# Start-up load order, early start of the first query blocks, and a split gather for the last expert row

A Trainium2 kernel in raw Bass, reviewed for correctness before it was run.

## The reference

~~~python
import jax, jax.numpy as jnp
from jax import lax
import numpy as np
D_MODEL = 1024
BATCH = 1
SEQ = 256
DEPTH = 2
DEC_BATCH = 8
DEC_SEQ = 4
PAST_LEN = 2048
PAGE_SIZE = 128
N_MIXERS = 2
N_A_LAYERS = (DEPTH + 1) // 2
N_B_LAYERS = DEPTH // 2
CHUNK = 128
D_A = 2 * D_MODEL
N_GROUPS_A = 8
D_GROUP_A = D_A // N_GROUPS_A
D_B = D_MODEL
CONV_W = 3
PEER_HEADS = 8
N_KEYS = 128
N_EXPERTS = N_KEYS * N_KEYS
D_QUERY = 256
D_HALF = D_QUERY // 2
TOPK_HALF = 16
TOPK = 16
PEER_BLOCK = 256
EPS = 1e-6
kernel_name = "hybrid_gmlp_shortconv_peer_step"
def rms_norm(x, g):
    xf = x.astype(jnp.float32)
    y = xf * lax.rsqrt(jnp.mean(xf * xf, axis=-1, keepdims=True) + EPS)
    return (y * g.astype(jnp.float32)).astype(x.dtype)
def layer_norm(x, g, b):
    xf = x.astype(jnp.float32)
    mu = jnp.mean(xf, axis=-1, keepdims=True)
    var = jnp.mean(jnp.square(xf - mu), axis=-1, keepdims=True)
    y = (xf - mu) * lax.rsqrt(var + EPS)
    return (y * g.astype(jnp.float32) + b.astype(jnp.float32)).astype(x.dtype)
def chunk_mlp_mixer(x, w_in, ln_g, ln_b, w_s, b_s, w_out):
    bsz, s_len, _ = x.shape
    L = min(s_len, CHUNK)
    C = s_len // L
    z = jax.nn.gelu(x @ w_in)
    u, v = jnp.split(z, 2, axis=-1)
    v = layer_norm(v, ln_g, ln_b)
    mask = jnp.tril(jnp.ones((L, L), dtype=bool))
    ws = jnp.where(mask[None], w_s[:, :L, :L], 0).astype(v.dtype)
    vc = v.reshape(bsz, C, L, N_GROUPS_A, D_GROUP_A)
    bias = jnp.transpose(b_s[:, :L]).astype(v.dtype)
    mixed = jnp.einsum('gij,bcjgd->bcigd', ws, vc) + bias[None, None, :, :, None]
    y = (u * mixed.reshape(bsz, s_len, D_A)) @ w_out
    return y, v
def short_conv_mixer(x, buf, w_in, conv_w, w_out):
    s_len = x.shape[1]
    b_gate, c_gate, h = jnp.split(x @ w_in, 3, axis=-1)
    z = c_gate * h
    zp = jnp.concatenate([buf.astype(z.dtype), z], axis=1)
    conv = sum(conv_w[k] * zp[:, k:k + s_len] for k in range(CONV_W))
    y = (b_gate * conv) @ w_out
    return y, zp[:, s_len:]
def peer_ffn(h, w_query, sub_keys, expert_u, expert_v):
    n_tok = h.shape[0]
    n_blk = -(-n_tok // PEER_BLOCK)
    hp = jnp.pad(h, ((0, n_blk * PEER_BLOCK - n_tok), (0, 0))).reshape(n_blk, PEER_BLOCK, D_MODEL)
    def block(xb):
        q = (xb @ w_query).reshape(PEER_BLOCK, PEER_HEADS, 2, D_HALF)
        s = jnp.einsum('thpd,hpkd->thpk', q.astype(jnp.float32), sub_keys.astype(jnp.float32))
        sv, si = lax.top_k(s, TOPK_HALF)
        cand = sv[:, :, 0, :, None] + sv[:, :, 1, None, :]
        cv, ci = lax.top_k(cand.reshape(PEER_BLOCK, PEER_HEADS, TOPK_HALF * TOPK_HALF), TOPK)
        i1 = jnp.take_along_axis(si[:, :, 0], ci // TOPK_HALF, axis=-1)
        i2 = jnp.take_along_axis(si[:, :, 1], ci % TOPK_HALF, axis=-1)
        idx = i1 * N_KEYS + i2
        g = jax.nn.softmax(cv, axis=-1)
        u_sel = expert_u[idx]
        a = jax.nn.gelu(jnp.einsum('thkd,td->thk', u_sel, xb))
        return jnp.einsum('thk,thkd->td', g.astype(a.dtype) * a, expert_v[idx])
    out = lax.map(block, hp)
    return out.reshape(n_blk * PEER_BLOCK, D_MODEL)[:n_tok]
def setup_inputs(seed: int = 0) -> dict:
    key = jax.random.key(seed)
    ks = jax.random.split(key, 20)
    f32 = jnp.float32
    nrm = lambda k, shape, scale: jax.random.normal(k, shape, f32) * scale
    return {
        "x_prompt": nrm(ks[0], (BATCH, SEQ, D_MODEL), 1.0),
        "x_sample": nrm(ks[1], (DEC_BATCH, DEC_SEQ, D_MODEL), 1.0),
        "state_conv": nrm(ks[2], (N_B_LAYERS, DEC_BATCH, CONV_W - 1, D_B), 0.5),
        "norm_mix": 1.0 + nrm(ks[3], (DEPTH, D_MODEL), 0.02),
        "norm_ffn": 1.0 + nrm(ks[4], (DEPTH, D_MODEL), 0.02),
        "norm_final": 1.0 + nrm(ks[5], (D_MODEL,), 0.02),
        "a_w_in": nrm(ks[6], (N_A_LAYERS, D_MODEL, 2 * D_A), D_MODEL ** -0.5),
        "a_ln_g": 1.0 + nrm(ks[7], (N_A_LAYERS, D_A), 0.02),
        "a_ln_b": nrm(ks[8], (N_A_LAYERS, D_A), 0.02),
        "a_w_s": nrm(ks[9], (N_A_LAYERS, N_GROUPS_A, CHUNK, CHUNK), CHUNK ** -0.5),
        "a_b_s": 1.0 + nrm(ks[10], (N_A_LAYERS, N_GROUPS_A, CHUNK), 0.02),
        "a_w_out": nrm(ks[11], (N_A_LAYERS, D_A, D_MODEL), D_A ** -0.5),
        "b_w_in": nrm(ks[12], (N_B_LAYERS, D_MODEL, 3 * D_B), D_MODEL ** -0.5),
        "b_conv_w": nrm(ks[13], (N_B_LAYERS, CONV_W, D_B), CONV_W ** -0.5),
        "b_w_out": nrm(ks[14], (N_B_LAYERS, D_B, D_MODEL), D_B ** -0.5),
        "peer_w_query": nrm(ks[15], (DEPTH, D_MODEL, PEER_HEADS * D_QUERY), D_MODEL ** -0.5),
        "peer_sub_keys": nrm(ks[16], (DEPTH, PEER_HEADS, 2, N_KEYS, D_HALF), D_HALF ** -0.5),
        "peer_expert_u": nrm(ks[17], (DEPTH, N_EXPERTS, D_MODEL), D_MODEL ** -0.5),
        "peer_expert_v": nrm(ks[18], (DEPTH, N_EXPERTS, D_MODEL), 0.5 * PEER_HEADS ** -0.5),
    }
def reference(x_prompt, x_sample, state_conv, norm_mix, norm_ffn, norm_final,
              a_w_in, a_ln_g, a_ln_b, a_w_s, a_b_s, a_w_out,
              b_w_in, b_conv_w, b_w_out,
              peer_w_query, peer_sub_keys, peer_expert_u, peer_expert_v):
    xp, xs = x_prompt, x_sample
    n_prompt_tok = BATCH * SEQ
    v_rows_sample, conv_prompt, conv_sample = [], [], []
    for i in range(DEPTH):
        j = i // N_MIXERS
        hp = rms_norm(xp, norm_mix[i])
        hs = rms_norm(xs, norm_mix[i])
        if i % N_MIXERS == 0:
            yp, _ = chunk_mlp_mixer(hp, a_w_in[j], a_ln_g[j], a_ln_b[j], a_w_s[j], a_b_s[j], a_w_out[j])
            ys, vs = chunk_mlp_mixer(hs, a_w_in[j], a_ln_g[j], a_ln_b[j], a_w_s[j], a_b_s[j], a_w_out[j])
            v_rows_sample.append(vs)
        else:
            zero_buf = jnp.zeros((BATCH, CONV_W - 1, D_B), hp.dtype)
            yp, bp = short_conv_mixer(hp, zero_buf, b_w_in[j], b_conv_w[j], b_w_out[j])
            ys, bs = short_conv_mixer(hs, state_conv[j], b_w_in[j], b_conv_w[j], b_w_out[j])
            conv_prompt.append(bp)
            conv_sample.append(bs)
        xp = xp + yp
        xs = xs + ys
        tok = jnp.concatenate([rms_norm(xp, norm_ffn[i]).reshape(-1, D_MODEL),
                               rms_norm(xs, norm_ffn[i]).reshape(-1, D_MODEL)], axis=0)
        f = peer_ffn(tok, peer_w_query[i], peer_sub_keys[i], peer_expert_u[i], peer_expert_v[i])
        xp = xp + f[:n_prompt_tok].reshape(xp.shape)
        xs = xs + f[n_prompt_tok:].reshape(xs.shape)
    y_prompt = rms_norm(xp, norm_final)
    y_sample = rms_norm(xs, norm_final)
    return (y_prompt, y_sample, jnp.stack(v_rows_sample), jnp.stack(conv_prompt), jnp.stack(conv_sample))
_drawn_inputs = setup_inputs
def setup_inputs(seed=0):
    import zlib
    import numpy as np
    out = dict(_drawn_inputs(seed))
    spreads = {}
    factors = {'norm_ffn': 3.031, 'norm_final': 7.282, 'a_ln_g': 2.82, 'a_ln_b': 4.316}
    for name, (base, spread) in spreads.items():
        noise = np.random.default_rng([zlib.crc32(name.encode()), seed]).standard_normal(out[name].shape)
        drawn = base * np.exp(spread * noise) if base else spread * noise
        out[name] = __import__('jax').numpy.asarray(drawn.astype(out[name].dtype))
    for name, factor in factors.items():
        out[name] = (out[name] * factor).astype(out[name].dtype)
    return out
~~~

## The kernel before

This version passed the check below.

Parts that the change does not touch are left out, as marked.

~~~python
from contextlib import ExitStack
import numpy as np
import concourse.bass as bass
from concourse import mybir
F32 = mybir.dt.float32
U32 = mybir.dt.uint32
ALU = mybir.AluOpType
ACT = mybir.ActivationFunctionType
AX_X = mybir.AxisListType.X
P = 128
D = 1024
KD = D // P
DA = 2 * D
KA = DA // P
LAYERS = 2
NT = 3
ROWS = [128, 128, 32]
COL = [0, 128, 256]
LCOL = [0, 0, 128]
TOK = 288
PASSES = [(0, (0,)), (0, (1, 2)), (1, (0,)), (1, (1, 2))]
WIDTH = [128, 160, 128, 160]
MAXW = max(WIDTH)
SB, SS = 8, 4
HEADS, NKEYS, TOPK = 8, 128, 16
HP = 2 * HEADS
EXPERTS = NKEYS * NKEYS
GROUPS = 8
EPS = 1e-6
FOLD = P // 32
FHEADS = HEADS // FOLD
NEG = -3.0e38
WCOLS = 256
WRING = 3
LAYER_CHUNKS = [
# ... lines 36 to 42 left out
CHUNKS = LAYER_CHUNKS[0] + LAYER_CHUNKS[1]
LAYER_CHUNK0 = [0, len(LAYER_CHUNKS[0])]
PASS_CHUNK0 = [sum(len(LAYER_CHUNKS[l]) for l, _ in PASSES[:n]) for n in range(len(PASSES) + 1)]
KEPT = [(1, 5, 9, 12, 14, 29, 30, 31), (0, 2, 4, 6, 8, 10, 13, 15, 18)]
LATE_B = 8
LATE_AT = {15: 8, 23: 12}
LATE_CHUNKS = {16 + b // 2: b // 2 - LATE_B // 2 for b in range(LATE_B, HP, 2)}
KEEP = len(KEPT[0])
GAIN_ROW, LN_ROW = {("mix", 0): 0, ("ffn", 0): 1, ("mix", 1): 2, ("ffn", 1): 3, ("final", 1): 4}, 5
RING = 7
DIAGS = 4
TILE_ITEMS = [HEADS * TOPK, HEADS * TOPK, FHEADS * TOPK]
ITEMS = [(l, t, i) for l in range(LAYERS) for t in range(NT) for i in range(TILE_ITEMS[t])]
ITEM0 = {(l, t): ITEMS.index((l, t, 0)) for l in range(LAYERS) for t in range(NT)}
LAST = {lt: n + TILE_ITEMS[lt[1]] - 1 for lt, n in ITEM0.items()}
# ... lines 58 to 85 left out
HOME, USES = plan_homes()
# ... lines 87 to 105 left out
SCORES = plan_scores()
# ... lines 107 to 241 left out
PARTS = [0.45, 0.65, 0.65, 0.45, 0.65, 0.5, 0.4, 0.5, 0.5, 0.4, 0.5, 0.6, 0.7, 0.7, 1.0]
SCANNED, SCORED, PICKED = 4, 11, len(PARTS) - 1
# ... lines 244 to 262 left out
ENGINES = ("DVE", "ACT", "PE")
BANKS = 6
READ = {"xT": "xT read", "v": "v read", "u": "u read", "bch": "bch read", "q": "q read", "s": "s read",
# ... lines 266 to 277 left out
ROOM = {
# ... lines 279 to 365 left out
PLAN, TURN, TURNS = plan_steps()
TURNS = max(TURNS, len(ITEMS) + 2)
def planned(engine, kinds):
    return [k for p in range(-1, TURNS) for k in PLAN[engine].get(p, []) if k[0] in kinds]
ROOTS = [(k[1], k[2], k[3]) if k[0] == "nstat" else ("ln", 0, k[1]) for k in planned("DVE", ("nstat", "lnstat"))]
ROUTES = [k[1:4] for k in planned("DVE", ("route",)) if k[4] == PICKED]
EXPS = [h for k in planned("ACT", ("exp",)) for h in ((k[1], k[2], k[3] + j) for j in range(dict(calls_of(*k[1:3]))[k[3]]))]
FORM = {r: g for g, r in READ.items() if r not in ("gate", "add", "napply", "lnrow", "qapply", "rscale")}
PE_STEPS = tuple(READ)
# ... lines 375 to 402 left out
G = plan_groups()
QUARTERS = [(k[0][:2], *k[1:]) for k in planned("ACT", ("vq read", "oq read"))]
# ... lines 405 to 423 left out
CHUNK_AFTER = plan_chunks()
def trunk(nc, x_tok, w_chunks, rows, ln_gain, ln_bias, w_s, b_s, conv_w, conv_state, sub_keys,
          expert_uv, gains_c, ident_c, iota_c, fold_c, tril_c, smask_c, ws2_c,
          y_tok, v_rows, conv_prompt, conv_sample):
    with ExitStack() as ctx:
        def sb(name, shape, dt=F32):
            return ctx.enter_context(nc.sbuf_tensor(name, shape, dt))
        def sem(name):
            return ctx.enter_context(nc.semaphore(name))
# ... lines 433 to 451 left out
        state = sb("state", [P, KD, SB, 2])
        cpn = sb("cpn", [P, KD, 2])
        csn = state
        stats = sb("stats", [P, 4, 6])
        mv = sb("mv", [P, NT, 2])
        root = sb("root", [P, NT])
        rstd = sb("rstd", [P, NT])
        msq = sb("msq", [P, NT])
        warm = sb("warm", [1, 1])
        msq4 = sb("msq4", [P, NT, 4])
        idx = [sb(f"idx{t}", [P, TILE_ITEMS[t]], U32) for t in range(NT)]
        gate = [sb(f"gate{t}", [P, TILE_ITEMS[t]]) for t in range(NT)]
        esum = [sb(f"esum{t}", [P, HEADS]) for t in range(NT)]
        erec = esum
        a_raw = sb("a_raw", [P, TOPK])
        a_gelu = sb("a_gelu", [P, TOPK])
        wgt = sb("wgt", [P, TOPK])
        diag = sb("diag", [P, DIAGS, 64])
        twin = sb("twin", [P, 64])
        turned = sb("turned", [P, 512])
        quarters = turned[:, :]
        x2q = keys[:, 0:2, :].rearrange("p a b -> p (a b)")
        yq, squares = turned[:, 0:256], turned[:, 256:512]
        eps = sb("eps", [P, 1])
        pick = sb("pick", [P, 4 * TOPK, TOPK])
# ... lines 477 to 503 left out
        psum = ctx.enter_context(nc.psum_tensor("psum", [P, 8 * 512], F32))
        acc = psum[:, BANKS * 512:8 * 512]
        def bank(key, n=512, rows=P, at=0):
            b = G[key][1]
            return psum[0:rows, b * 512 + at:b * 512 + at + n]
# ... lines 509 to 518 left out
        kept_landed = [sem(f"kept_landed{c}") for c in range(KEEP)]
        arena_landed, late_landed = sem("arena_landed"), sem("late_landed")
        part_used = sem("part_used")
        group_done = sem("group_done")
        vector_read, scalar_read = sem("vector_read"), sem("scalar_read")
        step = sem("step")
        xn2_spread = sem("xn2_spread")
        root_asked, root_taken = sem("root_asked"), sem("root_taken")
        ln_done, ws_ready = sem("ln_done"), sem("ws_ready")
        hastened = sem("hastened")
        scanned, scored, routed, exp_done = sem("scanned"), sem("scored"), sem("routed"), sem("exp_done")
        uv_landed = [sem(f"uv_landed{r}") for r in range(RING)]
        dotted, gelu_done, weighed = sem("dotted"), sem("gelu_done"), sem("weighed")
        twin_ready, normalised = sem("twin_ready"), sem("normalised")
        diag_ready = sem("diag_ready")
        v_tensor, acc_read = sem("v_tensor"), sem("acc_read")
        acc_turned = sem("acc_turned")
        x2_quartered, quarter_stat = sem("x2_quartered"), sem("quarter_stat")
        conv_ready = sem("conv_ready")
        v_rows_out, conv_out, y_out = sem("v_rows_out"), sem("conv_out"), sem("y_out")
        N_CONST = 9
        block = ctx.enter_context(nc.Block())
        def wait_group(e, key):
            e.wait_ge(group_done, G[key][0])
        def wait_norm(e, which, l, t, j=1):
            if (which, l, t) == ("ffn", 0, 0):
# ... lines 545 to 565 left out
        def _(sp):
            def load_chunk(n):
                l = 0 if n < PASS_CHUNK0[2] else 1
                c = n - max(p for p in PASS_CHUNK0 if p <= n)
# ... lines 570 to 573 left out
                if HOME[n] == ("arena", 0):
                    wait_group(sp, ("mix", 0, GROUPS - 1))
                if HOME[n] == ("late", 0):
                    wait_group(sp, ("mix", 1, GROUPS - 1))
                if HOME[n] == ("kept", 0) and l == 1:
                    wait_group(sp, ("mix", 1, GROUPS - 1))
                    sp.wait_ge(v_rows_out, 16)
                if HOME[n] in (("slot", 0), ("slot", 1)):
                    sp.wait_ge(ln_done, 2)
                if USES[HOME[n]][0] != n:
                    wait_unused(sp, USES[HOME[n]][USES[HOME[n]].index(n) - 1])
                place, landed = place_of(n)
                sp.dma_start(place, w_chunks[LAYER_CHUNK0[l] + c]).then_inc(landed, 16)
            sp.dma_start(x[0][:, 0:512], x_tok[0:P, 0:512]).then_inc(half_landed, 16)
            sp.dma_start(x[0][:, 512:D], x_tok[0:P, 512:D]).then_inc(x_landed[0], 16)
            place, landed = place_of(0)
            for q, done in ((1, quarter_landed[1]), (2, quarter_landed[2]), (3, landed)):
                s = slice(2 * q, 2 * q + 2)
                sp.dma_start(place[:, s, :], w_chunks[0][:, s, :]).then_inc(done, 16)
            place, landed = place_of(1)
            for s, done in ((slice(0, KD // 2), second_landed), (slice(KD // 2, KD), landed)):
                sp.dma_start(place[:, s, :], w_chunks[1][:, s, :]).then_inc(done, 16)
            for n in range(2, PASS_CHUNK0[2]):
                load_chunk(n)
                if 18 <= n < 20:
                    half = slice((n - 18) * HEADS, (n - 17) * HEADS)
                    sp.dma_start(keys[:, half, :], sub_keys[0][:, half, :]).then_inc(keys_landed, 16)
            wait_group(sp, ("s", 0, 2, 0, HP))
            sp.dma_start(keys[:, :, :], sub_keys[1]).then_inc(keys_landed, 16)
            for n in range(PASS_CHUNK0[2], PASS_CHUNK0[3]):
                load_chunk(n)
            late_chunks = {6: (20, 21), 10: (22, 23)}
            for c in range(PASS_CHUNK0[4] - PASS_CHUNK0[3]):
                for early in late_chunks.get(c, ()):
                    load_chunk(PASS_CHUNK0[3] + early)
                if c not in LATE_CHUNKS:
                    load_chunk(PASS_CHUNK0[3] + c)
            for t in range(2):
                wait_norm(sp, "final", 1, t)
                sp.dma_start(y_tok[COL[t]:COL[t] + ROWS[t], :], xn[t][0:ROWS[t], :]).then_inc(y_out, 16)
            sp.wait_ge(vector_read, G["gq", 1, 2][3])
            for q in (0, 1):
                sp.dma_start(y_tok[COL[2]:TOK, 256 * q:256 * (q + 1)], yq[32 * q:32 * q + 32, :]).then_inc(y_out, 16)
            sp.wait_ge(y_out, 16 * (2 + 4))
        @block.gpsimd
        def _(pool):
            wait_group(pool, ("v", 1, 0))
            for row in range(2):
                pool.dma_start(ln_full[:, row, :], (ln_gain, ln_bias)[row].partition_broadcast(P)
                               ).then_inc(ln_landed, 16)
            wait_group(pool, ("v", 4, 0))
            for dst, src in (
                (tril[:, :], tril_c), (wsm[:, :, :], w_s), (smask[:, :, :], smask_c), (ws2[:, :, :], ws2_c),
                (bias[:, :], b_s), (iota[:, :], iota_c), (fold[:, :], fold_c),
                (convw[:, :, :], conv_w), (state[:, :, :, :], conv_state),
            ):
                pool.dma_start(dst, src).then_inc(const_landed, 16)
            pool.dma_start(all_biases, b_s[0:GROUPS, :].rearrange("a b -> (a b)").partition_broadcast(P)
                           ).then_inc(bias_landed, 16)
            wait_group(pool, ("v", 7, 0))
            pool.dma_start(ffn_gain, rows[GAIN_ROW["ffn", 0]].partition_broadcast(P)).then_inc(ffn_gain_landed, 16)
            for t in (1, 2):
                pool.dma_start(x[t][0:ROWS[t], :], x_tok[COL[t]:COL[t] + ROWS[t], :]).then_inc(x_landed[t], 16)
            pool.dma_start(table, rows).then_inc(rows_landed, 16)
            for n, (l, t, i) in enumerate(ITEMS):
                if n < TOPK:
                    if n < 2:
                        pool.wait_ge(hastened, n + 1)
                    elif n == 8:
                        pool.wait_ge(routed, 1)
                elif i % TOPK == 0 and (l, t, i // TOPK) in ROUTES:
                    pool.wait_ge(routed, ROUTES.index((l, t, i // TOPK)) + 1)
                if ("slot", n) in USES:
                    wait_unused(pool, USES["slot", n][-1])
                if n >= RING:
                    pool.wait_ge(v_tensor, n - RING + 1)
                pool.indirect_dma_start(
                    uvring[:, n % RING, :], None, expert_uv,
                    bass.IndirectOffsetOnAxis(ap=idx[t][:, i:i + 1], axis=0),
                ).then_inc(uv_landed[n % RING], 16)
        @block.tensor
        def _(pe):
            def open_group(key):
                before = G[key][4]
                if before is not None:
                    pe.wait_ge(scalar_read if G[before][2] == "scalar" else vector_read, G[before][3])
            def scalar_has_read(key):
                pe.wait_ge(scalar_read, G[key][3])
            def chunk(n, c):
                m = PASS_CHUNK0[n] + c
                place, landed = place_of(m)
# ... lines 665 to 668 left out
                else:
                    loads = USES[HOME[m]].index(m) + 1
                pe.wait_ge(landed, 16 * loads)
                return place
            def row_of(r, cols):
                pe.wait_ge(ident_landed, 16)
                pe.wait_ge(rows_landed, 16)
                return ident[64:P, 64 + r:65 + r].to_broadcast([64, P]), table[:, cols]
            def weigh(n):
                l, t, _ = ITEMS[n]
                first, last, row = n == ITEM0[l, t], n == LAST[l, t], uvring[:, n % RING, :]
                if first and n:
                    pe.wait_ge(acc_read, list(LAST).index((l, t)))
                pe.wait_ge(diag_ready, n + 1)
                if t == 2:
                    for q in range(4):
                        mm = nc.tensor.matmul(acc[32 * q:32 * q + 32, 0:256], diag[:, n % DIAGS, 0:32],
                                              row[:, D + 256 * q:D + 256 * (q + 1)], start=first, stop=last)
                else:
                    for c in range(2):
                        for i in range(2):
                            j = i if c == 0 else 1 - i
                            mm = nc.tensor.matmul(acc[64 * j:64 * j + 64, 512 * i:512 * (i + 1)],
                                                  diag[64 * i:64 * i + 64, n % DIAGS, :],
                                                  row[64 * i:64 * i + 64, D + 512 * c:D + 512 * (c + 1)],
                                                  start=first, stop=last)
                mm.then_inc(v_tensor, 1)
            def blocks(n, name, b, act, cols):
                w = chunk(n, {"u": 8, "bch": 0, "q": 24 if n < 2 else 16}[name] + b // 2)
                key, j = (name, n, b), b % 2
                open_group(key)
                for k in range(KD):
                    mm = nc.tensor.matmul(bank(key, WIDTH[n]), w[:, k, j * P:(j + 1) * P], act[:, k, 0:cols],
                                          start=(k == 0), stop=(k == KD - 1))
                mm.then_inc(group_done, 1)
            def quarter_sums(key, at, act, w, start, stop):
                b0 = G[key][1] * 512 + at
                for kk in (0, 2, 4, 6, 1, 3, 5, 7):
                    f = 32 * (kk // 2)
                    mm = nc.tensor.matmul(psum[f:f + 32, b0:b0 + WCOLS], act[:, kk, :], w[:, kk, :],
                                          start=start and kk % 2 == 0, stop=stop and kk % 2 == 1)
                return mm
            def do(k):
                kind = k[0]
                if kind == "xT":
                    _, l, which, t, j = k
                    pe.wait_ge(ident_landed, 16)
                    if (l, t) == (0, 0):
                        if which == "ffn":
                            pe.wait_ge(vector_read, G["out", 0, j, 0][3])
                        elif j % 2 == 0:
                            pe.wait_ge((half_landed, x_landed[0])[j // 2], 16)
                        open_group(k)
                        for m in range(2):
                            c = (2 * j + m) * P
                            mm = nc.tensor.transpose(bank(k, P, at=m * P), x[0][:, c:c + P], ident[:, :])
                        mm.then_inc(group_done, 1)
                        return
                    wait_norm(pe, which, l, t, j)
                    open_group(k)
                    r = ROWS[t]
                    for m in range(4):
                        c = (4 * j + m) * P
                        mm = nc.tensor.transpose(bank(k, r, at=m * P), xn[t][0:r, c:c + P], ident[0:r, 0:r])
                    mm.then_inc(group_done, 1)
                elif kind == "v":
                    _, c, t = k
# ... lines 736 to 740 left out
                    for kk in range(KD):
                        if c == 0 and n == 0 and kk % 2 == 0:
                            scalar_has_read(("xT", 0, "mix", 0, kk // 2))
                            if kk < 6:
                                pe.wait_ge(quarter_landed[kk // 2], 16)
                        if c == 1 and n == 0 and kk == 0:
                            pe.wait_ge(second_landed, 16)
                        if n == 0 and (c, kk) in ((0, 6), (1, KD // 2)):
                            chunk(n, c)
                        mm = nc.tensor.matmul(bank(k, WCOLS, ROWS[t]), (xT if t else raw_T)[:, kk, 0:ROWS[t]],
                                              w[:, kk, :], start=(kk == 0), stop=(kk == KD - 1))
                    mm.then_inc(group_done, 1)
                elif kind == "vq":
                    _, c = k
# ... lines 755 to 759 left out
                    mm = quarter_sums(("vq", c // 2), c % 2 * WCOLS, xT[:, :, P:MAXW], w, True, True)
                    mm.then_inc(group_done if c % 2 else part_used, 1)
                elif kind == "oq":
                    _, l, c, h = k
# ... lines 764 to 767 left out
                    mm = quarter_sums(("oq", l, c), 0, act, w, h == 0, h == 1 - l)
                    mm.then_inc(group_done if h == 1 - l else part_used, 1)
                elif kind in ("vf", "of"):
                    from_ = ("vq" if kind == "vf" else "oq", *k[1:])
# ... lines 772 to 774 left out
                    nc.tensor.matmul(bank(k, cols, 32), fold[:, :], quarters[:, 0:cols], start=True, stop=True
                                     ).then_inc(group_done, 1)
                elif kind == "u":
                    _, n, b = k
                    if n == 0 and b == 0:
                        pe.wait_ge(vector_read, G["rr", 0][3])
                    blocks(n, "u", b, xT, WIDTH[n])
                elif kind == "rr":
                    open_group(k)
                    pe.wait_ge(rstd_ready, 1)
                    nc.tensor.matmul(bank(k, P), rstd[:, 0:1].to_broadcast([P, P]), ident[:, :], start=True, stop=True
                                     ).then_inc(group_done, 1)
                elif kind in ("gb", "lnb"):
                    if kind == "gb":
# ... lines 789 to 792 left out
                    matrix, values = row_of(r, slice(j * 512, (j + 1) * 512))
                    nc.tensor.matmul(bank(k), matrix, values, start=True, stop=True).then_inc(group_done, 1)
                elif kind == "gq":
                    open_group(k)
                    b0 = G[k][1] * 512
                    for q in range(4):
                        matrix, values = row_of(GAIN_ROW["final", 1], slice(256 * q, 256 * (q + 1)))
                        mm = nc.tensor.matmul(psum[32 * q:32 * q + 32, b0:b0 + 256],
                                              matrix[:, 0:32], values, start=True, stop=True)
                    mm.then_inc(group_done, 1)
                elif kind == "qsum":
                    open_group(k)
                    pe.wait_ge(quarter_stat, 1)
                    b0 = G[k][1] * 512
                    for q in range(4):
                        mm = nc.tensor.matmul(psum[32 * q:32 * q + 32, b0:b0 + 1], fold[:, :], msq[:, 2:3],
                                              start=True, stop=True)
                    mm.then_inc(group_done, 1)
                elif kind == "bch":
                    _, n, b = k
# ... lines 813 to 815 left out
                elif kind == "mix":
                    _, n, g = k
                    tiles = PASSES[n][1]
                    if g == 0:
                        pe.wait_ge(ws_ready, 1)
                        pe.wait_ge(const_landed, 16 * N_CONST)
                        if n == 0:
                            pe.wait_ge(ln_done, 2)
                        else:
                            pe.wait_ge(vector_read, G["lnb", 3, 1][3])
                    open_group(k)
                    both = bank(k, 2 * MAXW).rearrange("p (b t) -> p b t", t=MAXW)
                    for t in tiles:
# ... lines 829 to 835 left out
                        for j in range(2):
                            b = 2 * g + j
                            mm = nc.tensor.matmul(both[:, j, cols], v[t][0:r, b * P:(b + 1) * P], m,
                                                  start=(n == 0), stop=(n == 0 or j == 1))
                    mm.then_inc(group_done, 1)
                elif kind == "out":
                    _, l, c, h, t = k
# ... lines 843 to 846 left out
                    if c == 0:
                        if l == 0:
                            pe.wait_ge(vector_read, G["mix", n, 4 * h + 3][3])
                        else:
                            pe.wait_ge(vector_read, G["bch", n, 3 * KD - 1][3])
                    if h == 0:
                        open_group(key)
                    for kk in range(KD):
                        mm = nc.tensor.matmul(bank(key, WCOLS, ROWS[t]),
                                              act[:, h * KD + kk, LCOL[t]:LCOL[t] + ROWS[t]], w[:, kk, :],
                                              start=(h == 0 and kk == 0), stop=(h == last and kk == KD - 1))
                    if h == last:
                        mm.then_inc(group_done, 1)
                    elif n == 0:
                        mm.then_inc(part_used, 1)
                elif kind == "q":
                    _, n, b = k
                    if b == 0:
                        scalar_has_read(("xT", n // 2, "ffn", PASSES[n][1][-1], 1 if n else 3))
                    blocks(n, "q", b, lateT if n == 2 else xT, WIDTH[n])
                elif kind == "s":
                    _, l, t, first, count = k
                    n = 2 * l + (t > 0)
                    pe.wait_ge(keys_landed, 16 * (l + 2))
                    scalar_has_read(("q", n, first + count - 1))
                    open_group(k)
                    if t < 2:
                        for m in range(count):
                            hp = first + m
                            query = lateq[:, hp % 4, :] if n == 2 and hp >= LATE_B else qT[:, hp, 0:P]
                            mm = nc.tensor.matmul(bank(k, NKEYS, P, at=m * NKEYS), query, keys[:, hp, :],
                                                  start=True, stop=True)
                    else:
                        b0 = G[k][1] * 512
                        for f in range(FOLD):
                            for m in range(2 * FHEADS):
                                hp = 2 * FHEADS * f + m
                                mm = nc.tensor.matmul(
                                    psum[32 * f:32 * f + 32, b0 + m * NKEYS:b0 + (m + 1) * NKEYS],
                                    qT[:, hp, P:MAXW], keys[:, hp, :], start=True, stop=True)
                    mm.then_inc(group_done, 1)
            def keep_busy(tile, count, at):
                for _ in range(count):
                    nc.tensor.matmul(at, tile[:, :], tile[:, :], start=True, stop=True)
            pe.wait_ge(step, 1)
            keep_busy(zeros, 6, acc[:, 0:P])
            for p in range(-1, TURNS):
# ... lines 894 to 905 left out
        def _(act):
            summed, turns = [], []
            def read(key, out, func, n, rows=P, scale=1.0):
                wait_group(act, key)
                nc.scalar.activation(out, bank(key, n, rows), func, scale=scale).then_inc(scalar_read, 1)
            def do(k):
                kind = k[0]
# ... lines 913 to 920 left out
                elif kind == "xT read":
# ... lines 922 to 924 left out
                    if (l, t) == (0, 0):
                        act.wait_ge(gains_landed, 16)
                        for m in range(2):
                            to = (raw_T if which == "mix" else xT)[:, 2 * j + m, 0:P]
                            done = nc.scalar.mul(to, bank(key, P, at=m * P), gains[:, GAIN_ROW[which, 0], 2 * j + m:2 * j + m + 1])
                        done.then_inc(scalar_read, 1)
                        return
                    src = bank(key).rearrange("p (a b) -> p a b", b=P)[:, :, 0:ROWS[t]]
                    to = lateT if (l, which, t) == (1, "ffn", 0) else xT
                    nc.scalar.copy(to[:, 4 * j:4 * j + 4, LCOL[t]:LCOL[t] + ROWS[t]], src).then_inc(scalar_read, 1)
                elif kind == "v read":
                    _, c, t = k
                    if c == 0 and t == 1:
                        wait_unused(act, PASS_CHUNK0[1])
                    if c == 0 and t == 0:
                        act.wait_ge(rstd_ready, 1)
# ... lines 941 to 964 left out
                elif kind == "s read":
# ... lines 966 to 971 left out
                    if (l, t) == (0, 0):
                        act.wait_ge(rstd_ready, 2)
                        nc.scalar.mul(scores[:, slot, at:at + count, :].rearrange("p a b -> p (a b)"),
                                      bank(key, count * NKEYS), rstd[:, 0:1]).then_inc(scalar_read, 1)
                        return
                    nc.scalar.copy(scores[:, slot, :, :].rearrange("p a b -> p (a b)"), bank(key)).then_inc(scalar_read, 1)
                elif kind == "v rows":
                    act.wait_ge(vector_read, G["lnb", 3, 1][3])
                    act.dma_start(v_rows, v[2][0:32, :]).then_inc(v_rows_out, 16)
                elif kind == "spread":
                    _, l = k
                    wait_norm(act, "ffn", l, 2)
                    for f in range(1, FOLD):
                        nc.scalar.copy(xn[2][32 * f:32 * f + 32, :], xn[2][0:32, :]).then_inc(xn2_spread, 1)
                elif kind == "x2q":
                    act.wait_ge(vector_read, G["of", 1, 3][3])
                    act.wait_ge(acc_read, 3)
                    wait_group(act, ("s", 1, 2, 0, HP))
                    for q in range(4):
                        done = nc.scalar.copy(x2q[32 * q:32 * q + 32, :], x[2][0:32, 256 * q:256 * (q + 1)])
                    done.then_inc(x2_quartered, 1)
                elif kind == "qroot":
                    wait_group(act, ("qsum", 1, 2))
# ... lines 995 to 1024 left out
            def turn_sum(l, t):
                if t == 2:
                    turns.append((l, t))
                    return
                act.wait_ge(v_tensor, LAST[l, t] + 1)
                if turns:
                    act.wait_ge(acc_read, len(turns))
# ... lines 1032 to 1058 left out
        def _(dve):
            steps = [0]
            def did(instruction):
                steps[0] += 1
                instruction.then_inc(step, 1)
                return steps[0]
            def after(n):
                dve.wait_ge(step, n)
            def take_root(t):
# ... lines 1068 to 1083 left out
            def route(l, t, i, part):
                V = nc.vector
                H = dict(calls_of(l, t))[i]
# ... lines 1087 to 1198 left out
            def do(k):
# ... lines 1200 to 1223 left out
                elif kind == "first norm":
                    dve.wait_ge(ffn_gain_landed, 16)
                    dve.wait_ge(rstd_ready, 2)
                    nc.vector.scalar_tensor_tensor(out=xn[0][:, :], in0=x[0][:, :], scalar=rstd[:, 0:1], in1=ffn_gain,
                                                   op0=ALU.mult, op1=ALU.mult).then_inc(first_normed, 1)
                    dve.wait_ge(first_normed, 1)
                elif kind == "napply":
# ... lines 1231 to 1236 left out
                    for t in tiles:
# ... lines 1238 to 1241 left out
                        if t != tiles[-1]:
                            did(done)
                    done.then_inc(vector_read, 1)
                elif kind == "lnstat":
                    _, t = k
# ... lines 1247 to 1254 left out
                elif kind == "lnapply":
# ... lines 1256 to 1263 left out
                    nc.vector.scalar_tensor_tensor(out=v[t][:, cols], in0=v[t][:, cols],
                                                   scalar=rstd[:, t:t + 1], in1=ln_full[:, 1, cols],
                                                   op0=ALU.mult, op1=ALU.add).then_inc(ln_done, 1)
                elif kind == "lnrow":
                    _, q, a = k
# ... lines 1269 to 1276 left out
                    for t in (1, 2):
# ... lines 1278 to 1282 left out
                        if t == 1:
                            did(done)
                    done.then_inc(vector_read, 1)
                elif kind == "gate":
                    _, n, g = k
                    w = WIDTH[n]
                    wait_group(dve, ("mix", n, g))
                    dve.wait_ge(scalar_read, G["u", n, 2 * g + 1][3])
                    m = bank(("mix", n, g), 2 * MAXW).rearrange("p (b t) -> p b t", t=MAXW)
# ... lines 1292 to 1296 left out
                    nc.vector.tensor_tensor(uT[:, 2 * g:2 * g + 2, 0:w], uT[:, 2 * g:2 * g + 2, 0:w], m[:, :, 0:w],
                                            ALU.mult).then_inc(vector_read, 1)
                elif kind == "conv z":
                    _, n, c = k
# ... lines 1301 to 1308 left out
                    for j in range(2):
# ... lines 1310 to 1315 left out
                        if j == 0:
                            did(done)
                    done.then_inc(vector_read, 1)
                    after(steps[0])
                    dve.wait_ge(vector_read, G["bch", n, 6 * c + 3][3])
# ... lines 1321 to 1340 left out
                elif kind == "conv gate":
# ... lines 1342 to 1344 left out
                    for j in range(2):
# ... lines 1346 to 1348 left out
                        if j == 0:
                            did(done)
                    done.then_inc(vector_read, 1)
                    if n == 3 and c == 3:
                        dve.drain().then_inc(conv_ready, 1)
# ... lines 1354 to 1363 left out
                elif kind == "qstat":
                    dve.wait_ge(x2_quartered, 1)
                    dve.wait_ge(v_tensor, LAST[1, 2] + 1)
                    after(did(nc.vector.tensor_tensor(x2q, x2q, acc[:, 0:256], ALU.add)))
                    nc.vector.scalar_tensor_tensor(
                        out=squares, in0=x2q, scalar=1.0 / D, in1=x2q, op0=ALU.mult, op1=ALU.mult,
                        accum_out=msq[:, 2:3]).then_inc(quarter_stat, 1)
                elif kind == "qapply":
# ... lines 1372 to 1374 left out
                    nc.vector.scalar_tensor_tensor(
                        out=yq, in0=x2q, scalar=rstd[:, 2:3], in1=bank(("gq", 1, 2), 256),
                        op0=ALU.mult, op1=ALU.mult).then_inc(vector_read, 1)
                elif kind == "route":
                    route(*k[1:])
                elif kind == "recip":
                    _, l, t, i = k
                    H = dict(calls_of(l, t))[i]
# ... lines 1383 to 1385 left out
                    nc.vector.tensor_tensor(g, g, erec[t][:, i:i + H].unsqueeze(2).to_broadcast([P, H, TOPK]),
                                            ALU.mult).then_inc(normalised, 1)
            def dot(n):
                _, t, i = ITEMS[n]
                slot, c = n % RING, n % TOPK
                dve.wait_ge(uv_landed[slot], 16 * (n // RING + 1))
                nc.vector.scalar_tensor_tensor(
                    out=uvring[:, slot, 0:D], in0=uvring[:, slot, 0:D], scalar=1.0, in1=xn[t][:, :],
                    op0=ALU.mult, op1=ALU.mult, accum_out=a_raw[:, c:c + 1]).then_inc(dotted, 1)
            def add_sum(l, t):
                dve.wait_ge(v_tensor, LAST[l, t] + 1)
                if t == 2:
                    for q in range(4):
# ... lines 1399 to 1403 left out
                else:
# ... lines 1405 to 1409 left out
                    done = nc.vector.tensor_tensor(x[t][:, 512:D], x[t][:, 512:D], turned[:, :], ALU.add)
                done.then_inc(acc_read, 1)
                after(steps[0])
                dve.wait_ge(acc_read, list(LAST).index((l, t)) + 1)
            did(nc.vector.memset(zeros[:, :], 0.0))
            did(nc.vector.memset(eps[:, :], EPS))
# ... lines 1416 to 1423 left out
            for p in range(TURNS):
                if p in ITEM0.values():
                    l, t, _ = ITEMS[p]
                    wait_norm(dve, "ffn", l, t)
                    if t == 2:
                        dve.wait_ge(xn2_spread, (FOLD - 1) * (l + 1))
                if p < len(ITEMS):
                    dot(p)
                for lt, end in LAST.items():
                    if p == end + 2 and lt != (1, 2):
                        add_sum(*lt)
                for k in PLAN["DVE"].get(p, []):
                    do(k)
_OUTS = {"y_tok": (TOK, D), "v_rows": (32, DA), "conv_prompt": (P, KD, 2), "conv_sample": (P, KD, SB, 2)}
def kernel(x_prompt, x_sample, state_conv, norm_mix, norm_ffn, norm_final,
           a_w_in, a_ln_g, a_ln_b, a_w_s, a_b_s, a_w_out,
           b_w_in, b_conv_w, b_w_out,
           peer_w_query, peer_sub_keys, peer_expert_u, peer_expert_v):
    import concourse.bacc as bacc
    from concourse.bass_utils import run_bass_kernel_spmd
    matrices = {"a_in": a_w_in[0], "a_out": a_w_out[0], "wq0": peer_w_query[0], "wq1": peer_w_query[1],
                "b_in": b_w_in[0], "b_out": b_w_out[0]}
    rows = np.arange(P)
    a = {
        "x_tok": np.concatenate([np.asarray(x_prompt).reshape(-1, D), np.asarray(x_sample).reshape(-1, D)]),
        "w_chunks": np.stack([np.asarray(matrices[m])[r:r + D, c:c + WCOLS].reshape(KD, P, WCOLS).transpose(1, 0, 2)
# ... lines 1450 to 1456 left out
        "ws2_c": np.tile(np.asarray(a_w_s)[0].transpose(2, 0, 1)[0:SS, :, 0:SS], (SB, 1, 1)),
# ... lines 1458 to 1465 left out
        "iota_c": np.tile(np.arange(TOPK, dtype=np.float32), (P, 1)),
# ... lines 1467 to 1473 left out
    for name, arr in a.items():
        arrays[name + "_dram"] = arr = np.ascontiguousarray(arr)
        aps[name] = nc.dram_tensor(name + "_dram", arr.shape, mybir.dt.from_np(arr.dtype), kind="ExternalInput").ap()
    for name, shape in _OUTS.items():
        aps[name] = nc.dram_tensor(name + "_dram", shape, F32, kind="ExternalOutput").ap()
# ... lines 1479 to 1486 left out
~~~

## The change

The change shortens the head and the tail of the kernel. At the head, constants, later token tiles and sub-keys are loaded later, and weight chunks 26 to 36 are issued in an order that avoids waiting on a busy home. The first two query blocks also begin accumulating on the two ready k-slices before the last transpose of tile 0. At the tail, the last expert row is fetched as two half-row gathers with doubled indices, so its dot product can start when the `u` half lands while the `v` half is still in flight.

~~~diff
--- before.py
+++ after.py
@@ -460,8 +460,9 @@
         warm = sb("warm", [1, 1])
         msq4 = sb("msq4", [P, NT, 4])
         idx = [sb(f"idx{t}", [P, TILE_ITEMS[t]], U32) for t in range(NT)]
         gate = [sb(f"gate{t}", [P, TILE_ITEMS[t]]) for t in range(NT)]
+        halves = sb("halves", [P, 2], U32)
         esum = [sb(f"esum{t}", [P, HEADS]) for t in range(NT)]
         erec = esum
         a_raw = sb("a_raw", [P, TOPK])
         a_gelu = sb("a_gelu", [P, TOPK])
@@ -527,8 +528,9 @@
         ln_done, ws_ready = sem("ln_done"), sem("ws_ready")
         hastened = sem("hastened")
         scanned, scored, routed, exp_done = sem("scanned"), sem("scored"), sem("routed"), sem("exp_done")
         uv_landed = [sem(f"uv_landed{r}") for r in range(RING)]
+        halves_ready, v_landed = sem("halves_ready"), sem("v_landed")
         dotted, gelu_done, weighed = sem("dotted"), sem("gelu_done"), sem("weighed")
         twin_ready, normalised = sem("twin_ready"), sem("normalised")
         diag_ready = sem("diag_ready")
         v_tensor, acc_read = sem("v_tensor"), sem("acc_read")
@@ -592,13 +594,16 @@
                 sp.dma_start(place[:, s, :], w_chunks[0][:, s, :]).then_inc(done, 16)
             place, landed = place_of(1)
             for s, done in ((slice(0, KD // 2), second_landed), (slice(KD // 2, KD), landed)):
                 sp.dma_start(place[:, s, :], w_chunks[1][:, s, :]).then_inc(done, 16)
-            for n in range(2, PASS_CHUNK0[2]):
+            for n in range(2, 26):
                 load_chunk(n)
-                if 18 <= n < 20:
-                    half = slice((n - 18) * HEADS, (n - 17) * HEADS)
-                    sp.dma_start(keys[:, half, :], sub_keys[0][:, half, :]).then_inc(keys_landed, 16)
+            for half in (slice(0, HEADS), slice(HEADS, HP)):
+                sp.dma_start(keys[:, half, :], sub_keys[0][:, half, :]).then_inc(keys_landed, 16)
+            for n in (29, 32, 30, 31, 26, 34, 35, 36, 27, 28):
+                load_chunk(n)
+            for n in range(37, PASS_CHUNK0[2]):
+                load_chunk(n)
             wait_group(sp, ("s", 0, 2, 0, HP))
             sp.dma_start(keys[:, :, :], sub_keys[1]).then_inc(keys_landed, 16)
             for n in range(PASS_CHUNK0[2], PASS_CHUNK0[3]):
                 load_chunk(n)
@@ -616,22 +621,22 @@
                 sp.dma_start(y_tok[COL[2]:TOK, 256 * q:256 * (q + 1)], yq[32 * q:32 * q + 32, :]).then_inc(y_out, 16)
             sp.wait_ge(y_out, 16 * (2 + 4))
         @block.gpsimd
         def _(pool):
-            wait_group(pool, ("v", 1, 0))
+            wait_group(pool, ("v", 4, 0))
             for row in range(2):
                 pool.dma_start(ln_full[:, row, :], (ln_gain, ln_bias)[row].partition_broadcast(P)
                                ).then_inc(ln_landed, 16)
-            wait_group(pool, ("v", 4, 0))
+            wait_group(pool, ("v", 6, 0))
             for dst, src in (
                 (tril[:, :], tril_c), (wsm[:, :, :], w_s), (smask[:, :, :], smask_c), (ws2[:, :, :], ws2_c),
                 (bias[:, :], b_s), (iota[:, :], iota_c), (fold[:, :], fold_c),
                 (convw[:, :, :], conv_w), (state[:, :, :, :], conv_state),
             ):
                 pool.dma_start(dst, src).then_inc(const_landed, 16)
             pool.dma_start(all_biases, b_s[0:GROUPS, :].rearrange("a b -> (a b)").partition_broadcast(P)
                            ).then_inc(bias_landed, 16)
-            wait_group(pool, ("v", 7, 0))
+            wait_group(pool, ("mix", 0, GROUPS - 1))
             pool.dma_start(ffn_gain, rows[GAIN_ROW["ffn", 0]].partition_broadcast(P)).then_inc(ffn_gain_landed, 16)
             for t in (1, 2):
                 pool.dma_start(x[t][0:ROWS[t], :], x_tok[COL[t]:COL[t] + ROWS[t], :]).then_inc(x_landed[t], 16)
             pool.dma_start(table, rows).then_inc(rows_landed, 16)
@@ -646,8 +651,17 @@
                 if ("slot", n) in USES:
                     wait_unused(pool, USES["slot", n][-1])
                 if n >= RING:
                     pool.wait_ge(v_tensor, n - RING + 1)
+                if n == LAST[1, 2]:
+                    pool.wait_ge(halves_ready, 1)
+                    for h, done in ((0, uv_landed[n % RING]), (1, v_landed)):
+                        pool.indirect_dma_start(
+                            uvring[:, n % RING, h * D:(h + 1) * D], None,
+                            expert_uv.rearrange("e (h d) -> (e h) d", h=2),
+                            bass.IndirectOffsetOnAxis(ap=halves[:, h:h + 1], axis=0),
+                        ).then_inc(done, 16)
+                    continue
                 pool.indirect_dma_start(
                     uvring[:, n % RING, :], None, expert_uv,
                     bass.IndirectOffsetOnAxis(ap=idx[t][:, i:i + 1], axis=0),
                 ).then_inc(uv_landed[n % RING], 16)
@@ -679,8 +693,10 @@
                 first, last, row = n == ITEM0[l, t], n == LAST[l, t], uvring[:, n % RING, :]
                 if first and n:
                     pe.wait_ge(acc_read, list(LAST).index((l, t)))
                 pe.wait_ge(diag_ready, n + 1)
+                if n == LAST[1, 2]:
+                    pe.wait_ge(v_landed, 16)
                 if t == 2:
                     for q in range(4):
                         mm = nc.tensor.matmul(acc[32 * q:32 * q + 32, 0:256], diag[:, n % DIAGS, 0:32],
                                               row[:, D + 256 * q:D + 256 * (q + 1)], start=first, stop=last)
@@ -700,8 +716,16 @@
                 for k in range(KD):
                     mm = nc.tensor.matmul(bank(key, WIDTH[n]), w[:, k, j * P:(j + 1) * P], act[:, k, 0:cols],
                                           start=(k == 0), stop=(k == KD - 1))
                 mm.then_inc(group_done, 1)
+            def first_queries(b, ks):
+                w = chunk(0, 24)
+                for k in ks:
+                    if k % 2 == 0:
+                        scalar_has_read(("xT", 0, "ffn", 0, k // 2))
+                    mm = nc.tensor.matmul(bank(("q", 0, b), P), w[:, k, b * P:(b + 1) * P], xT[:, k, 0:P],
+                                          start=(k == 0), stop=(k == KD - 1))
+                return mm
             def quarter_sums(key, at, act, w, start, stop):
                 b0 = G[key][1] * 512 + at
                 for kk in (0, 2, 4, 6, 1, 3, 5, 7):
                     f = 32 * (kk // 2)
@@ -713,8 +737,12 @@
                 if kind == "xT":
                     _, l, which, t, j = k
                     pe.wait_ge(ident_landed, 16)
                     if (l, t) == (0, 0):
+                        if which == "ffn" and j == 3:
+                            for b in range(2):
+                                open_group(("q", 0, b))
+                                first_queries(b, range(0, 2))
                         if which == "ffn":
                             pe.wait_ge(vector_read, G["out", 0, j, 0][3])
                         elif j % 2 == 0:
                             pe.wait_ge((half_landed, x_landed[0])[j // 2], 16)
@@ -860,10 +888,13 @@
                     elif n == 0:
                         mm.then_inc(part_used, 1)
                 elif kind == "q":
                     _, n, b = k
+                    if n == 0 and b < 2:
+                        first_queries(b, range(2, KD)).then_inc(group_done, 1)
+                        return
                     if b == 0:
-                        scalar_has_read(("xT", n // 2, "ffn", PASSES[n][1][-1], 1 if n else 3))
+                        scalar_has_read(("xT", n // 2, "ffn", PASSES[n][1][-1], 1))
                     blocks(n, "q", b, lateT if n == 2 else xT, WIDTH[n])
                 elif kind == "s":
                     _, l, t, first, count = k
                     n = 2 * l + (t > 0)
@@ -1433,8 +1464,17 @@
                     if p == end + 2 and lt != (1, 2):
                         add_sum(*lt)
                 for k in PLAN["DVE"].get(p, []):
                     do(k)
+                if p == TURN["route", 1, 2, 0, PICKED]:
+                    last_idx = idx[2][:, TILE_ITEMS[2] - 1:TILE_ITEMS[2]]
+                    after(did(nc.vector.tensor_copy(cposf[:, 0:1], last_idx)))
+                    for h in range(2):
+                        done = nc.vector.tensor_scalar(halves[:, h:h + 1], cposf[:, 0:1], 2.0, float(h),
+                                                       ALU.mult, ALU.add)
+                        if h == 0:
+                            did(done)
+                    done.then_inc(halves_ready, 1)
 _OUTS = {"y_tok": (TOK, D), "v_rows": (32, DA), "conv_prompt": (P, KD, 2), "conv_sample": (P, KD, SB, 2)}
 def kernel(x_prompt, x_sample, state_conv, norm_mix, norm_ffn, norm_final,
            a_w_in, a_ln_g, a_ln_b, a_w_s, a_b_s, a_w_out,
            b_w_in, b_conv_w, b_w_out,
~~~

## The check

The check is the build for the chip, then a run in the instruction-level simulator with its race detector on. The run must end, and the outputs must be finite and agree with the reference within bounds. The ways it can end:

A. it passes
B. a data race: two accesses to the same memory (SBUF, PSUM or DRAM) that nothing orders, a PSUM bank conflict among them
C. a semaphore race: a wait that different increments can meet, or an increment or clear that is not ordered with a wait and can change what the wait sees
D. deadlock or hang: instructions wait on each other for ever, whether the build finds the cycle, the simulator stops, or the run times out
E. NaN or inf turns up in an output or on the way
F. wrong values: finite, but they differ from the reference by more than the check allows
G. a read of memory that was never written or still holds another tile's data, or an access out of bounds
H. the build refuses the kernel: no space, an operand or instruction that the hardware rules do not allow, or a check of the builder such as low-precision accumulation
I. the chip stops the program with an error

## The review, before the run

**Split gather, destinations and semaphores.** The two transfers write disjoint halves, `uvring[:, n % RING, h * D:(h + 1) * D]`. Both come after `pool.wait_ge(v_tensor, n - RING + 1)`, so the slot's former item has been multiplied by PE, and its dot came before that through `diag_ready`.
- The `u` half adds 16 to `uv_landed[n % RING]`, as the whole row did. The wait `16 * (n // RING + 1)` in `dot` still counts correctly.
- The `v` half adds 16 to `v_landed`, a semaphore with one producer. PE waits for 16 before reading `row[:, D + 256 * q:...]`.
- `dot` writes only `0:D` in place, so it does not touch the half still landing.

**Split gather, indices.** `"e (h d) -> (e h) d"` with h=2 makes row 2e the `u` half and row 2e+1 the `v` half. With both layers in one table the largest index is 2*32767+1 = 65535, which is exact in fp32 and in the U32 output.

**`halves`.** DVE writes column 0, then column 1, and only the second instruction increments `halves_ready`. The kernel already relies on in-order completion this way in `conv gate` and `napply`. The add comes from one place and Pool waits for 1. The copy into `cposf` is followed by `after(did(...))`, so the two `tensor_scalar` reads are ordered.

**Least trusted place.** `nc.vector.tensor_copy(cposf[:, 0:1], last_idx)` reads `idx[2]`, which the PICKED part of `route` wrote on the same engine. The Trainium skill ("VectorE: DVE Perf Modes") says program order alone does not make such a read safe. The kernel agrees: `first norm` waits on its own `first_normed`.
- No `dve.wait_ge(routed, ...)` stands in the new block.
- It is safe if `route` ends in a wait or drain, or if a later step of that turn supplies one. The end of `route` is not shown.
- The same lines assume that call 0 of tile (1, 2) covers both heads. `FHEADS` is 2 and `pick` has room for two heads, so that is likely.

**Early queries.** `first_queries(b, range(0, 2))` opens with k=0 and `start=True`. The q step finishes k=2..7 with `stop=True` and one `group_done` increment, at the old position in PE order, so every count in `G` stays valid.
- Reads of `xT` are covered by `scalar_has_read(("xT", 0, "ffn", 0, k // 2))` at each even k. That includes the fourth transpose at k=6, which replaces the old `1 if n else 3`.
- Both blocks use halves of chunk 24, which SP loads in `range(2, 26)`.
- The groups stay open across the last transpose. That is safe in distinct banks, since a start clears bits only within its own bank (the skill's "PSUM — Partial Sum Buffer"). With six rotating banks, xT 3, q 0 and q 1 do not collide. Their earlier owners should be `out` or older groups, which are already readable.

**Load order.** Layer 0 has 16+8+8 = 32 chunks, so 33 is chunk 1 of the second pass. It is in `KEPT[0]` and needs no load, so its absence from the list is correct. The order is safe if 32, 34, 35 and 36 do not follow 26, 27 or 28 in the same home. Otherwise `wait_unused` could block SP before the needed load. `HOME` is hidden, and so is the way `arena_landed` is counted. Chunks 29 to 31 have kept homes of their own on first use.

**Deferred loads.** Moving loads later shrinks the time a buffer is occupied, and since the later users here wait for each landing, it creates no overlap. The danger is a cycle: `x[1]`, `x[2]` and `table` now wait for mix group 7 of pass 0. That fails only if DVE needs tile 1, or PE needs `rows_landed`, before that group. Pass-1 work appears to be filler after pass 0. `ffn_gain` is first needed after the output projection. Constants after v 6 and layer-norm rows after v 4 still precede their readers. `keys_landed` still reaches 32 before the scores.

**Space.** `halves` adds 8 bytes per partition to a crowded SBUF, and two semaphores are added. Neither looks fatal.

Chances: A 0.61, B 0.18, C 0.03, D 0.08, E 0.01, F 0.02, G 0.02, H 0.04, I 0.01

Forecast: A

## The result

The version failed with a data race.

~~~text
RaceCondition: Single-core race (core 0)
READ(idx2) without proper synchronization with prior op WRITE(idx2) which is DVE instruction #1684, but this READ is only synchronized with DVE instructions through #1683.
Prior Instruction I-15659 : DVE TensorScalarPtr out=[dt.uint32@idx2_set:[[32, 128], [1, 32]]] in=[dt.float32@cposf_set:[[64, 128], [32, 2], [1, 16]], 16384] op0=AluOpType.add reverse0=False op1=AluOpType.bypass reverse1=False apply_transpose=False is_tensor_scalar_addr=False is_scalar_tensor_tensor=False is_tensor_tensor_scan=False negate_second_output=False  update:S[routed]++1
Current Instruction I-15660 : DVE TensorCopy out=[dt.float32@cposf_set:[[64, 128], [1, 1]]] in=[dt.uint32@idx2_set+31:[[32, 128], [1, 1]]]  update:S[step]++1
~~~

## The repair

A later version passed the same check. Against the failing version:

~~~diff
--- before.py
+++ after.py
@@ -1460,18 +1460,19 @@
                         dve.wait_ge(xn2_spread, (FOLD - 1) * (l + 1))
                 if p < len(ITEMS):
                     dot(p)
                 for lt, end in LAST.items():
                     if p == end + 2 and lt != (1, 2):
                         add_sum(*lt)
                 for k in PLAN["DVE"].get(p, []):
                     do(k)
                 if p == TURN["route", 1, 2, 0, PICKED]:
+                    dve.wait_ge(routed, ROUTES.index((1, 2, 0)) + 1)
                     last_idx = idx[2][:, TILE_ITEMS[2] - 1:TILE_ITEMS[2]]
                     after(did(nc.vector.tensor_copy(cposf[:, 0:1], last_idx)))
                     for h in range(2):
                         done = nc.vector.tensor_scalar(halves[:, h:h + 1], cposf[:, 0:1], 2.0, float(h),
                                                        ALU.mult, ALU.add)
                         if h == 0:
                             did(done)
                     done.then_inc(halves_ready, 1)
 _OUTS = {"y_tok": (TOK, D), "v_rows": (32, DA), "conv_prompt": (P, KD, 2), "conv_sample": (P, KD, SB, 2)}
~~~

## Why

**The fault.** The new tail block reads on DVE a column that DVE has just written, with no wait on that write:

`last_idx = idx[2][:, TILE_ITEMS[2] - 1:TILE_ITEMS[2]]`
`after(did(nc.vector.tensor_copy(cposf[:, 0:1], last_idx)))`

`TILE_ITEMS[2]` is `FHEADS * TOPK`, which is 2 × 16 = 32, so the copy reads column 31. The tool prints this as `idx2_set+31:[[32, 128], [1, 1]]`.

The prior access is a DVE instruction that writes all 32 columns, `out=[dt.uint32@idx2_set:[[32, 128], [1, 32]]]`. It adds the constant 16384 to two runs of 16 values from `cposf`. 16384 equals `EXPERTS` (128 × 128), so this is the last step that forms layer 1's table indices. It carries `update:S[routed]++1`.

**Order of events.** The two are I-15659 and I-15660, adjacent in the trace. The writer is DVE instruction #1684, and the reader is synchronised only "through #1683".

The writer increments `routed`, not `step`. A wait made with `after(n)` counts only `step`, and no instruction between the write and the copy raises `step`, so ahead of the copy such a wait can cover earlier parts of `route` but not this last instruction. `routed` was there for Pool: `pool.wait_ge(routed, ROUTES.index((l, t, i // TOPK)) + 1)`. The change gives the column a DVE reader and no matching wait.

The `after` in the second quoted line comes too late to help. It waits for the copy itself, so it orders the copy before the two `tensor_scalar` instructions. It does not order the index write before the copy.

**The repair.** One line is added ahead of the copy:

`dve.wait_ge(routed, ROUTES.index((1, 2, 0)) + 1)`

It waits on the semaphore that the writer raises on completion, with the count Pool uses for the same call. The copy therefore starts after the indices have landed. This is a cure and does not merely silence the check, because the missing completion order now exists.

The same wait also orders a second overlap. The writer reads `cposf` in two runs of 16 that include column 0, and the copy then writes `cposf[:, 0:1]`. The message does not name this pair. Whether the detector would object to it alone is not settled.

**What has nothing to do with it.** The repair changes nothing else, and the repaired version passed. The following therefore stand as written:
- the reordered weight chunks and the later sub-keys, constants and tiles;
- `first_queries` and its early opening of two groups;
- the two half-row gathers, the `v_landed` wait on PE and the size of `halves`;
- the single increment of `halves_ready` on the second `tensor_scalar`.

**Not settled.** The end of `route` is left out above. That its last instruction goes unwaited on DVE is known from the message and not from its source. The values the failing version would have produced are not shown.

## On a chip

Harm on a chip is likely: `halves` would be computed from old contents of the column, and the last gather would fetch wrong expert rows for the sample tokens with no error. This rests on the Trainium skill, "VectorE: DVE Perf Modes", which reports that a `tensor_copy` of the tail of a tile written by the immediately preceding Vector instruction, with no semaphore between, read stale data. That measurement was on bf16 columns; this exact uint32 case was not run on a chip.

## The review in hindsight

The review found the exact line, called it the least trusted place and noted that no `dve.wait_ge(routed, ...)` stands in the block. It then forecast A, with 0.18 on B. What went wrong is the weight put on the condition "It is safe if `route` ends in a wait or drain, or if a later step of that turn supplies one." The condition named the right question, though only a wait or an explicit drain that covers the last write would do. A favourable hidden ending was taken as the likelier case.

Visible code argued against that. `routed` is the hand-off to Pool, so the instruction that finishes the indices, or one after it, had to raise `routed`. If the finishing instruction itself raised it, a `step` wait for earlier instructions would not cover it. In several visible places DVE itself waits on a semaphore that its own instruction has raised. In `add_sum`, `done.then_inc(acc_read, 1)` is followed by `after(steps[0])` and then by a separate `dve.wait_ge(acc_read, ...)`. `conv z` does the same with `vector_read`. In the shown code the only reader of `idx` before the change was Pool, so nothing visible required such a wait inside `route`.

The review also checked `cposf` only forward, from the copy to its readers. It did not ask who still used column 0 when the copy overwrote it.

Its clearance of the gathers, the early query groups, the load order and the space held: all of them are unchanged in the version that passed.

## What to carry to other kernels

When a change gives a buffer a new reader on the engine that writes it, find the last writing instruction and look for a wait that covers it, or an explicit drain, before the read. A wait on the engine's own step counter for earlier instructions does not cover a later one that signals another semaphore. Program order on the Vector engine is no substitute for that wait or drain. If the needed wait or drain could only be in code that cannot be seen, count it as missing unless the visible convention puts it there.
